# A change to a kernel

A Trainium2 kernel in Tile. Each change is traced through the code before it is run; then its result is given, and at the end why.

## The inputs

From the reference program:

~~~python
D_MODEL = 1024
BATCH = 1
SEQ = 1024
DEPTH = 1
DEC_BATCH = 8
DEC_SEQ = 8
PAST_LEN = 4096
PAGE_SIZE = 128
N_HEADS = 16
N_KV_HEADS = 4
HEAD_DIM = 64
Q_PER_KV = N_HEADS // N_KV_HEADS
ATTN_WIDTH = N_HEADS * HEAD_DIM
KV_WIDTH = N_KV_HEADS * HEAD_DIM
WINDOW = 128
BLOCK = 128
SSM_WIDTH = D_MODEL // 2
SSM_GROUP = 16
SSM_GROUPS = SSM_WIDTH // SSM_GROUP
SSM_STATE = 64
DT_MIN = 1e-3
DT_MAX = 1e-1
D_FF = 2816
IN_WIDTH = ATTN_WIDTH + 2 * KV_WIDTH + SSM_WIDTH + 2 * D_MODEL
SPLIT_POINTS = (
    ATTN_WIDTH,
    ATTN_WIDTH + KV_WIDTH,
    ATTN_WIDTH + 2 * KV_WIDTH,
    ATTN_WIDTH + 2 * KV_WIDTH + SSM_WIDTH,
    ATTN_WIDTH + 2 * KV_WIDTH + SSM_WIDTH + D_MODEL,
)
RMS_EPS = 1e-6
NEG_BIG = -1e30
kernel_name = 'hybrid_swa_sink_s5_macaron_step'
~~~

The reference program's inputs, by name, type and shape:

~~~text
x_prompt: float32 [1, 1024, 1024]
x_sample: float32 [8, 8, 1024]
cache_k_win: float32 [1, 8, 128, 4, 64]
cache_v_win: float32 [1, 8, 128, 4, 64]
state_ssm_re: float32 [1, 8, 32, 64]
state_ssm_im: float32 [1, 8, 32, 64]
ffn_a_norm: float32 [1, 1024]
ffn_a_gate: float32 [1, 1024, 2816]
ffn_a_up: float32 [1, 1024, 2816]
ffn_a_down: float32 [1, 2816, 1024]
mix_norm: float32 [1, 1024]
w_in: float32 [1, 1024, 4096]
attn_sinks: float32 [1, 16]
ssm_lambda_re: float32 [1, 32, 64]
ssm_lambda_im: float32 [1, 32, 64]
ssm_log_dt: float32 [1, 32]
ssm_b_re: float32 [1, 32, 64, 16]
ssm_b_im: float32 [1, 32, 64, 16]
ssm_c_re: float32 [1, 32, 16, 64]
ssm_c_im: float32 [1, 32, 16, 64]
ssm_d: float32 [1, 512]
glu_a: float32 [1, 512, 1024]
glu_b: float32 [1, 512, 1024]
w_out: float32 [1, 1024, 1024]
ffn_b_norm: float32 [1, 1024]
ffn_b_gate: float32 [1, 1024, 2816]
ffn_b_up: float32 [1, 1024, 2816]
ffn_b_down: float32 [1, 2816, 1024]
final_norm: float32 [1024]
~~~

## The kernel

This version passes the check below. Parts that the changes do not touch are left out, as marked.

~~~python
import math
from contextlib import ExitStack
import concourse.bass as bass
import concourse.tile as tile
from concourse import mybir
F32 = mybir.dt.float32
F32R = mybir.dt.float32r
AF = mybir.ActivationFunctionType
OP = mybir.AluOpType
D = 1024
KC = 8
QC = 272
HC = 2 * QC
# ... lines 14 to 16 left out
T = 1088
NB = 43
NG = 32
# ... lines 20 to 55 left out
class Kern:
# ... lines 57 to 60 left out
        s.per = E(tc.tile_pool(name="per", bufs=1))
        s.psum = E(tc.tile_pool(name="psum", bufs=1, space=bass.MemoryType.PSUM))
# ... lines 63 to 65 left out
        s.pending = []
# ... lines 67 to 71 left out
    def bank(s, tag, name):
        return s.psum.tile([128, 512], F32, tag=tag, bufs={"d": 3, "a": 2, "b": 2, "m": 1}[tag], name=name)
    def B(s, shape, name, dt=F32R):
        return s.per.tile(shape, dt, tag="B", bufs=NB, name=name)
    def t(s, name, n=408):
        return s.per.tile([128, n], F32, tag="t", bufs=6, name=name)
    def sm(s, shape, name, dt=F32):
        return s.per.tile(shape, dt, tag="s", bufs=5, name=name)
    def small(s, shape, name, bufs=1):
        return s.per.tile(shape, F32, tag="sm_" + name, bufs=bufs, name=name)
    def dr(s, shape, name):
        return s.dram.tile(shape, F32, name=name)
    def split(s, raw, hi, lo, eng=None):
        s.nc.scalar.activation(hi, raw, AF.Copy)
        (eng or s.nc.vector).tensor_sub(lo, raw, hi.bitcast(F32))
    def mm3(s, ps, ops, every=8, more=False):
        n = 3 * len(ops)
        i = 0
        for wh, wl, xh, xl in ops:
# ... lines 91 to 96 left out
        for _ in range(n):
# ... lines 98 to 105 left out
    def consts(s):
# ... lines 107 to 111 left out
        nc.scalar.activation(one, one, AF.Silu)
        s.id = s.c1[:, C_ID:C_ID + 128]
        s.sgn = s.c1[:, C_SG:C_SG + 1]
        s.gains = s.cst.tile([128, 4, KC], F32, name="gains")
        for i, n in enumerate(("ffn_a_norm", "mix_norm", "ffn_b_norm", "final_norm")):
# ... lines 117 to 127 left out
    def spread(s, c, r, ph):
        ps = s.bank("m", f"rbc{ph}_{c}")
        for i, m in s.tiles_of(c):
            s.nc.tensor.transpose(ps[:, i * 128:i * 128 + m], r[:m, i:i + 1].to_broadcast([m, 128]), s.id[:m, :m])
        return ps
    def h_of(s, c, k, rbc, g, eng=None):
        o, n = CH[c]
        if k not in s.hh:
            s.hh[k], s.hl[k] = s.B([128, T], f"hh{k}"), s.B([128, T], f"hl{k}")
        t = s.t(f"hraw{g}_{c}_{k}")
        s.nc.vector.scalar_tensor_tensor(t[:, :n], s.x[k][:, o:o + n], s.gains[:, g, k:k + 1], rbc[:, :n], op0=OP.mult, op1=OP.mult)
        s.split(t[:, :n], s.hh[k][:, o:o + n], s.hl[k][:, o:o + n], eng or s.nc.gpsimd)
    def hsplit(s, sub, op, raw, eng):
        hi, lo = s.B([128, 4, QC], f"{op}h{sub}"), s.B([128, 4, QC], f"{op}l{sub}")
        s.split(raw, hi, lo, eng)
        s.hop[sub, op] = hi, lo
    def hop_steps(s, sub, R, plain=False):
        V = s.nc.vector
        t = {}
        def get(k):
            return t[k] if k in t else R[k]
        def sum(n, a, b, into):
            def f():
                x = s.B([128, 4, QC], f"{n}raw{sub}", F32) if into is None else get(into)
                V.tensor_sub(x, get(a), get(b))
                t[n] = x
            return f
        def h(n, k):
            return lambda: s.hsplit(sub, n, get(k), V)
        st = [sum("t1", (1, 0), (0, 0), (0, 0)), sum("t2", (1, 1), "t1", None), h("t2", "t2"), h("t1", "t1"),
              sum("t3", (1, 1), (1, 0), (1, 0)), h("t3", "t3"), sum("t4", (0, 1), "t2", "t2"), h("t4", "t4")]
        if not plain:
            st = [h("b11", (0, 0))] + st[:4] + [h("b21", (0, 1))] + st[4:] + [h("b22", (1, 1))]
        return st
    def need_op(s, sub, op):
        while (sub, op) not in s.hop:
            s.pop()
        return s.hop[sub, op]
    def quarters(s, sub):
        return {(e, i): s.B([128, 4, QC], f"raw{e}{i}_{sub}", F32) for e in range(2) for i in range(2)}
    def normed(s, c):
        sub, e = divmod(c - 10, 2)
        o = CH[c][0]
        if e == 0:
            s.R = s.quarters(sub)
        R = s.R
# ... lines 174 to 186 stand in the diff
        xt, w, wr = {}, {}, {}
        def load(i):
            m = 128 if i < 8 else 64
            t = s.B([128, D], f"xt{i}", F32)
            src = s.a["x_prompt"][0, i * 128:(i + 1) * 128, :] if i < 8 else s.a["x_sample"].rearrange("b t d -> (b t) d")
            nc.sync.dma_start(t[:m], src)
            xt[i] = t, m
        def wload(j):
            st = {}
            for n in ("gate", "up"):
                s.wtile(s.a[f"ffn_a_{n}"][0, :, j * 128:(j + 1) * 128], f"{n}c{j}", st, n)
                wr[j, n] = st[n]
                w[j, n] = s.B([128, KC, 128], f"{n}c{j}h"), s.B([128, KC, 128], f"{n}c{j}l")
        def wsplit(j, n, i):
            q = slice(4 * i, 4 * i + 4)
            h, l = w[j, n]
            s.split(wr[j, n][:, q], h[:, q], l[:, q], P)
        for i in range(3):
            load(i)
        wload(0)
        for i in range(3, 5):
            load(i)
        X = [s.B([128, 2, HC], f"x0_{q}", F32) for q in range(4)]
# ... lines 210 to 225 left out
        def tr(ps, c, i, k):
            t, m = xt[i]
            TE.transpose(ps[:, c:c + m], t[:m, k * 128:(k + 1) * 128], s.id[:m, :m])
        T0 = {(0, 0): 0, (0, 1): 2, (1, 0): 4, (1, 1): 6}
        rb, R, bt = {}, {}, {}
        def bc(sub, e):
            i0 = T0[sub, e]
            ps = s.bank("m", f"rbp{sub}{e}")
            for i in range(i0, min(i0 + 3, 9)):
                q, n = grp[i]
                m = xt[i][1]
                TE.transpose(ps[:, (i - i0) * 128:(i - i0) * 128 + m], ms[q][:m, n:n + 1].to_broadcast([m, 128]), s.id[:m, :m])
            o = sub * HC + e * QC - i0 * 128
            rb[sub, e] = ps[:, o:o + QC]
        def raw(sub, e, k):
            if (sub, e, k // 4) not in R:
                R[sub, e, k // 4] = s.B([128, 4, QC], f"raw{e}{k // 4}_{sub}", F32) if sub == 0 else Y[e, k // 4]
            r = R[sub, e, k // 4]
            x = X[k // 2][:, k % 2, e * QC:(e + 1) * QC] if sub == 0 else r[:, k % 4, :]
            V.scalar_tensor_tensor(r[:, k % 4, :], x, s.gains[:, 0, k:k + 1], rb[sub, e], op0=OP.mult, op1=OP.mult)
        def hilo(sub, e, k, lo):
            n = f"b{k // 4 + 1}{e + 1}"
            if (sub, n) not in s.hop:
                s.hop[sub, n] = s.B([128, 4, QC], f"{n}h{sub}"), s.B([128, 4, QC], f"{n}l{sub}")
            h, l = s.hop[sub, n]
            r = R[sub, e, k // 4][:, k % 4, :]
# ... lines 252 to 255 left out
        def spill(sub, q):
            d = s.xd
            if sub == 0:
                nc.sync.dma_start(d[2 * q:2 * q + 2, :, 0:HC].rearrange("k p t -> p k t"), X[q])
            else:
                e, i = divmod(q, 2)
                nc.sync.dma_start(d[4 * i:4 * i + 4, :, HC + e * QC:HC + (e + 1) * QC].rearrange("k p t -> p k t"), Y[e, i])
# ... lines 263 to 277 left out
        s.hop = {}
        ps = [s.bank(t, f"xtr0_{k}") for k, t in enumerate("mdddaabb")]
# ... lines 280 to 304 left out
        hid = {}
        def feed(sub, e):
            out = [lambda: raw(sub, e, 0)]
            for k in range(KC):
                def f(k=k):
                    hilo(sub, e, k, False)
                    if k + 1 < KC:
                        raw(sub, e, k + 1)
                    hilo(sub, e, k, True)
                out.append(f)
# ... lines 315 to 318 left out
        def steps(sub):
            Rq = {(e, i): R[sub, e, i] for e in range(2) for i in range(2)}
            hs[sub] = s.hop_steps(sub, Rq, True)
        def hstep(sub, i):
            return lambda: hs[sub][i]()
        prep = g.prep()
        def nextp():
            next(prep, None)
# ... lines 327 to 329 left out
        todo = {}
        def put(p, *fs):
            todo.setdefault(p, []).extend(fs)
        for k in range(KC - 1):
            put((0, k), f00[k + 2])
        for k in range(KC):
            put((0, k), lambda k=k: xcopy(k, 384, p4[k // 2][:, k % 2 * 256:k % 2 * 256 + 256], A))
        put((0, 1), lambda: wsplit(0, "gate", 1))
        put((0, 2), lambda: wsplit(0, "up", 1), lambda: stats(3))
        put((0, 3), lambda: stats(4), lambda: rstd(1))
        put((0, 7), lambda: bc(0, 1), f01[0], f01[1])
        for k in range(KC - 1):
            put((1, k), f01[k + 2])
        for i, (n, h) in enumerate((("gate", 0), ("up", 0), ("gate", 1), ("up", 1))):
            put((1, 2 * i), lambda n=n, h=h: wsplit(1, n, h))
        for q in range(4):
            put((1, 4 + q), lambda q=q: spill(0, q))
# ... lines 347 to 350 left out
        for k in range(KC):
# ... lines 352 to 359 left out
        for q in range(4):
            put((3, 1), lambda q=q: spill(1, q))
# ... lines 362 to 364 left out
        for k in range(KC - 2):
            put((4, k), f10[k + 3])
        put((4, 7), lambda: bc(1, 1), f11[0], f11[1])
        for k in range(KC - 1):
            put((5, k), f11[k + 2])
        put((4, 0), g.load)
        put((6, 0), lambda: steps(1))
        for i in range(8):
            put((6, i), hstep(1, i))
        for k in range(KC):
# ... lines 375 to 408 stand in the diff
        if m == 0:
            s.sq[c] = s.t(f"sqsum{ph}_{c}")
            nc.scalar.activation(s.sq[c][:, :n], s.x[m][:, o:o + n], AF.Square)
            return
        t = s.t(f"sqt{ph}_{c}_{m}")
        nc.scalar.activation(t[:, :n], s.x[m][:, o:o + n], AF.Square)
        s.sq_flush()
# ... lines 416 to 421 left out
    def norm_steps(s, c, ph, g, raw=None):
        nc = s.nc
        st = {}
        sq = s.sq[c]
        def one():
            ps = s.bank("m", f"ssp{ph}_{c}")
# ... lines 428 to 437 left out
        def h(k):
            s.h_of(c, k, st["rbc"], g)
            if k == KC - 1:
                s.hready = c + 1
        pre = [lambda: None] * 3 + [one] + [lambda: None] * 2 + [two]
        if raw:
            return pre + [lambda k=k: raw(k, st["rbc"]) for k in range(KC)]
        return pre + [lambda k=k: h(k) for k in range(KC)]
    def wtile(s, src, name, st, key):
        r = s.B([128, KC, 128], "r" + name, F32)
        s.nc.sync.dma_start(r, src.rearrange("(k p) f -> p k f", p=128))
        st[key] = r
    def wsplit(s, st, key, shape, name, eng=None):
        hi, lo = s.B(shape, name + "h"), s.B(shape, name + "l")
        s.split(st[key], hi, lo, eng)
        st[key] = hi, lo
    def hops(s, w, c, w2=None):
# ... lines 455 to 466 stand in the diff
        steps = []
        for n in range(N):
            steps += [("P1", n)] + ([("D", n - 1)] if n else []) + [(k, n) for k in ("P6", "P5", "P27")]
        steps.append(("D", N - 1))
        made = {"P1": ("a11",), "D": ("a22", "s4"), "P6": ("s2",), "P5": ("s1",), "P27": ("s3", "a12")}
        def load(n):
            if n >= N:
                return
            j = units[n][0][0]
            st_ = {}
            for w in ("gate", "up"):
                s.wtile(s.a[f"ffn_{ph}_{w}"][0, :, j * 128:(j + 1) * 128], f"{w}{ph}{j}_{n}", st_, w)
            raw[n] = st_["gate"], st_["up"]
# ... lines 480 to 493 left out
        def tasks(i):
# ... lines 495 to 506 left out
            if i + 1 < len(steps):
                kind, n = steps[i + 1]
                if kind in ("P6", "D"):
                    out.append(lambda: sums(kind, n))
            return out
        def prod(ps, n, a, sub, b, more):
            w = ops[n, a]
            bh, bl = s.need_op(sub, b)
            yield from s.mm3(ps[:, :QC], [(w[:, 0, k, :], w[:, 1, k, :], bh[:, k, :], bl[:, k, :]) for k in range(4)], 6, more)
        def half(j, sub):
            if j not in hid:
                hid[j] = s.B([128, T], f"hid{ph}{j}", F32)
            o = sub * HC
            return hid[j][:, o:o + QC], hid[j][:, o + QC:o + HC]
        def p1(n, e):
            j, sub = units[n][e]
            x = s.bank("ab"[n % 2], f"X{ph}{j}_{sub}")
            h1, h2 = half(j, sub)
            st[n, e] = d = {"X": x, "h1": h1, "h2": h2}
            yield from prod(x, n, "a11", sub, "b11", False)
            A.activation(h1, x[:, :QC], AF.Copy)
            yield
        def p6(n, e):
            j, sub = units[n][e]
            d = st[n, e]
            yield from prod(d["X"], n, "s2", sub, "t2", True)
            d["u"] = s.t(f"u{ph}{j}_{sub}")[:, :QC]
            A.activation(d["u"], d["X"][:, :QC], AF.Copy)
            yield
        def p5(n, e):
            j, sub = units[n][e]
            d = st[n, e]
            d["V"] = s.bank("d", f"V{ph}{j}_{sub}")
            yield from prod(d["V"], n, "s1", sub, "t1", False)
            yield
        def p2(n, e):
            j, sub = units[n][e]
            d = st[n, e]
            y = s.bank("d", f"Y{ph}{j}_{sub}")
            yield from prod(y, n, "a12", sub, "b21", False)
            V.tensor_add(d["h1"], d["h1"], y[:, :QC])
            A.activation(d["h1"], d["h1"], AF.Silu)
            yield
        def p7(n, e):
            j, sub = units[n][e]
            d = st[n, e]
            yield from prod(d["X"], n, "s3", sub, "t3", True)
            A.activation(d["h2"], d["V"][:, :QC], AF.Copy)
            V.tensor_add(d["h2"], d["h2"], d["X"][:, :QC])
            yield
        def p4(n, e):
            j, sub = units[n][e]
            d = st[n, e]
            yield from prod(d["X"], n, "a22", sub, "t4", True)
            V.tensor_mul(d["h1"], d["h1"], d["X"][:, :QC])
            yield
        def p3(n, e):
            j, sub = units[n][e]
            d = st[n, e]
            yield from prod(d["V"], n, "s4", sub, "b22", True)
            V.tensor_add(d["u"], d["u"], d["V"][:, :QC])
# ... lines 568 to 574 stand in the diff
            def load(u):
                load(0)
            def prep(u):
                for i in range(-1, LEAD):
                    for f in tasks(i):
                        f()
                        yield
            def main(u):
                s.hop_live = True
                for i, (kind, n) in enumerate(steps):
                    if kind == "P1":
                        load(n + 1)
                    es = range(len(units[n]))
# ... lines 588 to 596 left out
                    for p in parts:
                        for _ in p:
# ... lines 599 to 603 left out
                            yield None if n < N - 1 else "load" if kind in ("P1", "P6") or i < len(steps) - 3 else "open"
                    for f in fs:
                        f()
                s.hop = {}
        return U()
# ... lines 609 to 611 left out
    def d_unit(s, ph, js, last=None):
        nc = s.nc
        stt = {}
        class U:
            st = stt
            def load(u):
                st = u.st
                for j in js:
                    r = s.B([128, D], f"rdown{ph}{j}", F32)
                    nc.sync.dma_start(r, s.a[f"ffn_{ph}_down"][0, j * 128:(j + 1) * 128, :])
                    st[j] = r
                    r = s.B([128, T], f"rhid{ph}{j}", F32)
                    nc.sync.dma_start(r, s.hd[j])
                    s.hid[j] = r
                if js[0] == 0:
                    s.need_x(0)
            def prep(u):
                st = u.st
                eng = s.nc.vector
                for j in js:
                    hi, lo = s.B([128, T], f"hidh{ph}{j}"), s.B([128, T], f"hidl{ph}{j}")
                    s.split(s.hid[j], hi, lo, eng)
                    s.hid[j] = hi, lo
                    yield
                    s.wsplit(st, j, [128, D], f"dn{ph}{j}", eng)
                    yield
            def one(u, m, c):
# ... lines 639 to 641 left out
                ps = s.bank("ddadb"[u.n % 5], f"psd{ph}{js[0]}_{m}_{c}")
                yield from s.mm3(ps[:, :n], [(st[j][0][:, m * 128:(m + 1) * 128], st[j][1][:, m * 128:(m + 1) * 128],
                                              s.hid[j][0][:, o:o + n], s.hid[j][1][:, o:o + n]) for j in js])
                xs = s.need_x(m)[:, o:o + n]
                nc.vector.scalar_tensor_tensor(xs, ps[:, :n], 0.5, xs, op0=OP.mult, op1=OP.add)
            def main(u):
                if last is None:
                    order = [(0, 0), (0, 1), (1, 0), (1, 1), (0, 2), (1, 2)] + [(m, c) for m in range(2, KC) for c in range(3)]
                    for i, (m, c) in enumerate(order):
                        yield from u.one(m, c)
                        if i % 2:
                            yield
                    return
                for c in range(3):
                    for m in range(KC):
                        yield from u.one(m, c)
                        s.sq_add(c, m, last[0])
                        yield
                    s.sq_flush()
                    s.pending += s.norm_steps(c, *last)
        return U()
    def last_unit(s, ph, js):
        nc = s.nc
        V, A, TE = nc.vector, nc.scalar, nc.tensor
        u = s.d_unit(ph, js)
        st = u.st
        xt, rs = {}, {}
        def main():
            rs["g"] = s.B([128, D], "gfin", F32)
            nc.sync.dma_start(rs["g"], s.a["final_norm"].unsqueeze(0).to_broadcast([128, D]))
            def trans(i):
                o, m = i * 128, 128 if i < 8 else 64
                xt[i] = s.B([128, D], f"xf{i}", F32)
                for hf in range(2):
                    ps = s.bank("ab"[hf], f"xft{i}_{hf}")
                    for q in range(4):
                        TE.transpose(ps[:m, q * 128:(q + 1) * 128], s.x[hf * 4 + q][:, o:o + m], s.id)
                    A.activation(xt[i][:m, hf * 512:(hf + 1) * 512], ps[:m], AF.Copy)
            trans(0)
            yield
            for i in range(9):
# ... lines 683 to 687 left out
                for hf in range(2):
                    sl = slice(hf * 512, hf * 512 + 512)
                    ps = s.bank("d", f"psl{i}_{hf}")
                    yield from s.mm3(ps[:m], [(s.hid[j][0][:, o:o + m], s.hid[j][1][:, o:o + m], st[j][0][:, sl], st[j][1][:, sl]) for j in js])
                    V.scalar_tensor_tensor(x[:m, sl], ps[:m], 0.5, x[:m, sl], op0=OP.mult, op1=OP.add)
                    jk = s.sm([128, 512], f"jk{i}_{hf}")
                    A.activation(jk[:m], x[:m, sl], AF.Square, accum_out=two[:m, hf:hf + 1])
                    if hf == 0 and i:
                        out(i - 1)
                    if hf:
# ... lines 698 to 705 left out
        def out(i):
            o, m = i * 128, 128 if i < 8 else 64
            x = xt[i]
            dst = s.o[0][0, o:o + 128, :] if i < 8 else s.o[1].rearrange("b t d -> (b t) d")
            for hf in range(2):
                sl = slice(hf * 512, hf * 512 + 512)
                V.scalar_tensor_tensor(x[:m, sl], x[:m, sl], rs[i][:m], rs["g"][:m, sl], op0=OP.mult, op1=OP.mult)
                (nc.sync, nc.scalar)[hf].dma_start(dst[:, sl], x[:m, sl])
        u.main = main
        return u
    def ssm_setup(s):
        nc, a = s.nc, s.a
        V, A = nc.vector, nc.scalar
        s.tab1, s.tab2, s.tab3 = s.dr([NG, 128, 320], "tab1"), s.dr([NG, 128, 256], "tab2"), s.dr([NG, 128, 256], "tab3")
        kpad = s.dr([16, NG, 256], "kpad")
        prm, ae, inp = s.B([128, 34, 32], "prm", F32), s.B([128, T], "ae", F32), s.B([128, 2, 512], "ssmin", F32)
        s.keep = s.small([128, 3, 32], "keep")
        free = list(range(34))
        def P():
            return prm[:, free.pop(0), :]
# ... lines 726 to 734 stand in the diff
        def load_part(q):
# ... lines 736 to 751 stand in the diff
            nc.tensor.transpose(ps[:, i * 32:(i + 1) * 32], lam[:, i, :], s.id[:32, :32])
        lr, li, dt, mg, ang = P(), P(), P(), P(), P()
        V.tensor_copy(lr, ps[:, 0:32])
        V.tensor_copy(li, ps[:, 32:64])
        yield
        e, c, p0 = P(), P(), P()
        V.memset(e, EULER)
# ... lines 759 to 762 left out
        nc.gpsimd.tensor_tensor(p0, e, ldt, op=OP.pow)
        for _ in range(4):
            yield
        V.scalar_tensor_tensor(c, ldt, ECORR, p0, op0=OP.mult, op1=OP.mult)
# ... lines 767 to 784 left out
        hf, z, s2, c2, sn, cs = P(), P(), P(), P(), P(), P()
        V.tensor_scalar(hf, r, 0.5, None, op0=OP.mult)
        V.tensor_mul(z, hf, hf)
# ... lines 788 to 793 left out
        V.scalar_tensor_tensor(s2, s2, 1.0, hf, op0=OP.add, op1=OP.mult)
        V.tensor_scalar(c2, c2, 1.0, None, op0=OP.add)
        V.scalar_tensor_tensor(sn, s2, 2.0, c2, op0=OP.mult, op1=OP.mult)
# ... lines 797 to 799 left out
        V.tensor_scalar(t8, ang, 8.0, None, op0=OP.mult)
        p8, q8 = turns(t8)
        yield
        V.tensor_scalar(rhi, p8, M14, None, op0=OP.add)
        V.tensor_scalar(rhi, rhi, M14, None, op0=OP.subtract)
# ... lines 805 to 807 left out
        V.scalar_tensor_tensor(c, ld, ECORR, p1, op0=OP.mult, op1=OP.mult)
# ... lines 809 to 822 left out
        den, rd, nr, fr, fi, t1, t2 = hf, z, s2, c2, sn, cs, ang
# ... lines 824 to 828 left out
        V.tensor_scalar(nr, ar, 1.0, None, op0=OP.subtract)
# ... lines 830 to 840 left out
        def bc(x, n):
            return x.unsqueeze(1).to_broadcast([128, n, 32])
# ... lines 843 to 859 left out
        V.tensor_scalar(EI, EI, sg, None, op0=OP.mult)
        V.tensor_scalar(AR, AR, ns, None, op0=OP.mult)
# ... lines 862 to 864 left out
        for q in range(8):
            g0 = 4 * q
            it = inp[:, q % 2, :]
            gs = slice(g0, g0 + 4)
            def coef(x, lo, hi):
                n = hi - lo
                return x[:, lo:hi, gs].rearrange("p t g -> p g t").unsqueeze(3).to_broadcast([128, 4, n, 16])
            def chan(x, n):
                return x.rearrange("p (g c) -> p g c", g=4).unsqueeze(2).to_broadcast([128, 4, n, 16])
            pc = s.bank("m", f"cT{q}")
# ... lines 875 to 881 left out
            V.tensor_mul(W, coef(EI, 0, 8), chan(bsw, 8))
            yield
            V.tensor_add(S, S, W)
            yield
            yield
            pv = s.bank("m", f"vl{q}")
            for g in range(4):
# ... lines 889 to 896 stand in the diff
            yield
# ... lines 898 to 904 stand in the diff
            for g in range(4):
                nc.tensor.matmul(pk[:16, g * 128:(g + 1) * 128], S[:, g, 0, :], C[:, g, 0:8, :].rearrange("p t c -> p (t c)"), start=True, stop=True)
            ks = s.sm([16, 4, 128], f"ks{q}")
            A.activation(ks, pk[:16].rearrange("p (g x) -> p g x", g=4), AF.Copy)
            dg = s.small([16, 4, 16], "dg", 2)
# ... lines 910 to 916 stand in the diff
            yield
# ... lines 918 to 924 stand in the diff
            ph, kk = s.sm([128, 4, 128], f"ph{q}"), s.sm([128, 4, 128], f"kk{q}")
            kc = s.sm([128, 4, 128], f"kc{q}")
            iob = io.unsqueeze(1).to_broadcast([128, 4, 128])
            lo = s.sm([128, 4, 128], f"lo{q}")
            V.tensor_mul(ph, iob, rhi[:, gs].unsqueeze(2).to_broadcast([128, 4, 128]))
            V.tensor_mul(lo, iob, rlo[:, gs].unsqueeze(2).to_broadcast([128, 4, 128]))
            yield
            V.tensor_add(kk, ph, lo)
            V.tensor_scalar(kk, kk, 1.0 / PI2, MAG, op0=OP.mult, op1=OP.add)
            yield
            V.tensor_scalar(kc, kk, MAG, C14, op0=OP.subtract, op1=OP.mult)
            V.tensor_scalar(kk, kk, MAG, PI2 - C14, op0=OP.subtract, op1=OP.mult)
            yield
            V.tensor_sub(ph, ph, kc)
            V.tensor_sub(lo, lo, kk)
            yield
            V.tensor_add(ph, ph, lo)
            V.tensor_scalar(ph, ph, PIC, -PIC, op0=OP.min, op1=OP.max)
            yield
            A.activation(kk, ph, AF.Sin, scale=0.5)
            A.activation(kk, kk, AF.Square)
# ... lines 946 to 956 stand in the diff
        for j in range(4):
            u = s.B([128, 8, 136], f"U{j}", F32)
            for r in range(8):
                s.nc.sync.dma_start(u[r * 16:(r + 1) * 16], s.ud[j * 128:(j + 1) * 128, 7 - r, :].rearrange("(g c) b -> c g b", c=16))
            s.U.append(u)
    def state_load(s):
        nc, a = s.nc, s.a
        s.hz = s.B([128, T], "hz", F32)
# ... lines 965 to 974 left out
    def state_in(s):
        nc = s.nc
        h, z, w = s.h0r
        ps = s.bank("m", "h0T")
        for i in range(4):
            nc.tensor.transpose(ps[:, i * 128:(i + 1) * 128], h[:, i, :], s.id)
        nc.scalar.activation(z[:, :, 0:8], ps[:, 0:256].rearrange("p (b g) -> p g b", g=NG), AF.Copy)
        nc.scalar.activation(w, ps[:, 256:512].rearrange("p (b g) -> p g b", g=NG), AF.Copy)
# ... lines 983 to 986 left out
    def tab_load(s, i):
        g, n = s.batches[i]
        t1, t2, t3 = (s.B([128, n, w], f"tab{x}_{i}", F32) for x, w in ((1, 320), (2, 256), (3, 256)))
        for t, d in ((t1, s.tab1), (t2, s.tab2), (t3, s.tab3)):
            s.nc.sync.dma_start(t, d[g:g + n].rearrange("g p x -> p g x"))
        s.tabs[i] = t1, t2, t3
    def ssm_core(s):
        nc = s.nc
        V, A = nc.vector, nc.scalar
        s.yd = s.dr([128, NG, 136], "yd")
        batches, tabs, load = s.batches, s.tabs, s.tab_load
        st = {}
        def u(g):
            return s.U[g // 8][:, g % 8, :]
        def front(i):
            g, n = batches[i]
            t1, _, t3 = tabs[i]
            pv, pw = s.bank("a", f"sv{i}"), s.bank("b", f"sw{i}")
# ... lines 1005 to 1020 left out
            for j in range(n):
                V.tensor_tensor_scan(G3[:, j, :], s.keep[:, 0, g + j:g + j + 1].to_broadcast([128, 128]), x3[:, j, :], initial=0.0, op0=OP.mult, op1=OP.add)
# ... lines 1023 to 1046 left out
        for _ in range(10):
# ... lines 1048 to 1062 left out
        V = nc.vector
        f = s.fend
        ps = s.bank("m", "endp")
# ... lines 1066 to 1081 left out
        ps = s.bank("m", "ends_p")
# ... lines 1083 to 1090 left out
    def u_unit(s, ms):
        nc = s.nc
        st = {}
        class U:
            def load(u):
                for m in ms:
                    s.wtile(s.a["w_in"][0, :, 1536 + m * 128:1664 + m * 128], f"wu{m}", st, m)
            def prep(u):
                for m in ms:
                    s.wsplit(st, m, [128, KC, 128], f"wu{m}")
                    yield
            def main(u):
                ur = {}
                for c, (o, n) in ((c, CH[c]) for c in CP):
                    s.need_h(c)
                    if ms[-1] == 3:
                        for k in range(3 * c, min(3 * c + 3, KC)):
                            nc.sync.dma_start(s.xd[k], s.x[k])
                    for m in ms:
                        ps = s.bank("d", f"psu_{m}_{c}")
                        yield from s.mm3(ps[:, :n], s.hops(st[m], c))
                        if c == 0:
                            ur[m] = s.B([128, 8, 136], f"ur{m}", F32)
                        dst = ur[m].rearrange("p s b -> p b s")
                        np_ = n if c < 2 else 256
                        nc.scalar.activation(dst[:, 8 + o // 8:8 + (o + np_) // 8, :], ps[:, :np_].rearrange("p (b s) -> p b s", s=8), AF.Copy)
                        if c == 2:
                            nc.scalar.activation(dst[:, 0:8, :], ps[:, 256:320].rearrange("p (b s) -> p b s", s=8), AF.Copy)
                            nc.sync.dma_start(s.ud[m * 128:(m + 1) * 128], ur[m])
                        yield
                if ms[-1] == 3:
                    s.state_load()
                    s.batches, s.tabs = [(g, min(3, NG - g)) for g in range(0, NG, 3)], {}
                    s.tab_load(0)
                    s.tab_load(1)
                    s.load_u()
        return U()
    def kv_unit(s):
        nc = s.nc
        st = {}
        class U:
            def load(u):
                for q in range(4):
                    r = s.B([128, 2, 512], f"rkv{q}", F32)
                    nc.sync.dma_start(r, s.a["w_in"][0, q * 256:(q + 1) * 256, 1024:1536].rearrange("(k p) f -> p k f", p=128))
                    st[q] = r
            def prep(u):
                for q in range(4):
                    s.wsplit(st, q, [128, 2, 512], f"wkv{q}")
                    yield
            def main(u):
                for i in range(9):
                    o, m = i * 128, 128 if i < 8 else 64
                    ps = s.bank("d", f"pskv{i}")
                    yield from s.mm3(ps[:m], [(s.hh[k][:, o:o + m], s.hl[k][:, o:o + m], st[k // 2][0][:, k % 2, :], st[k // 2][1][:, k % 2, :]) for k in range(KC)])
                    kv = s.sm([128, 512], f"kv{i}")
                    nc.scalar.activation(kv[:m], ps[:m], AF.Copy)
                    nc.sync.dma_start(s.kvd[o:o + m], kv[:m])
                    if i == 7:
                        for j in range(2):
                            nc.sync.dma_start(s.o[2 + j][0, 0].rearrange("w g d -> w (g d)"), kv[:, j * 256:(j + 1) * 256])
                    if i == 8:
                        for j in range(2):
                            nc.sync.dma_start(s.o[4 + j][0, :, 120:128].rearrange("b t g d -> b t (g d)"), kv[:m, j * 256:(j + 1) * 256])
                    yield
                for j, n in enumerate(("cache_k_win", "cache_v_win")):
                    nc.sync.dma_start(s.o[4 + j][0, :, 0:120], s.a[n][0, :, 8:128])
        return U()
    def col_unit(s, col, name, evac, end=None):
        st = {}
        class U:
            def load(u):
                s.wtile(s.a["w_in"][0, :, col:col + 128], name, st, 0)
            def prep(u):
                s.wsplit(st, 0, [128, KC, 128], name)
                yield
            def main(u):
                for c, (o, n) in ((c, CH[c]) for c in CP):
                    ps = s.bank("d", f"ps{name}_{c}")
                    yield from s.mm3(ps[:, :n], s.hops(st[0], c))
                    evac(c, o, n, ps)
                    yield
                if end:
                    end()
# ... lines 1175 to 1182 left out
    def ga_unit(s, f):
        def evac(c, o, n, ps):
            A = s.nc.scalar
# ... lines 1186 to 1190 left out
    def q_unit(s, f):
        g, pair = divmod(f, 2)
        def evac(c, o, n, ps):
            A, V = s.nc.scalar, s.nc.vector
# ... lines 1195 to 1239 left out
    def attn_period(s, g):
        nc = s.nc
        V, A, TE = nc.vector, nc.scalar, nc.tensor
        KH, KL = s.B([128, D], f"KH{g}"), s.B([128, D], f"KL{g}")
        for hf in range(2):
# ... lines 1245 to 1310 left out
    def attn_late(s, g, i, sm):
        nc = s.nc
        V, A, TE = nc.vector, nc.scalar, nc.tensor
# ... lines 1314 to 1352 left out
        for _ in range(3):
# ... lines 1354 to 1373 left out
    def attn_sample(s):
        nc, a = s.nc, s.a
        V, A, TE = nc.vector, nc.scalar, nc.tensor
        kn, kc = s.kn, s.kc
        vn, KN = kn[0:64, 512:768], kn[:, 768:1024].rearrange("p (g k) -> p g k", g=4)
        KT, P, PT, Z = {}, {}, {}, {}
        at = s.sm([128, 8, 8, 8], "sat")
# ... lines 1381 to 1429 left out
        ps = s.bank("b", "knT")
# ... lines 1431 to 1472 left out
    def glu_unit(s, m):
        nc = s.nc
        V, A = nc.vector, nc.scalar
        st = {}
        class U:
            def load(u):
                r = s.B([128, 2, 4, 128], f"rglu{m}", F32)
                for i, n in enumerate(("glu_a", "glu_b")):
                    nc.sync.dma_start(r[:, i], s.a[n][0, :, m * 128:(m + 1) * 128].rearrange("(k p) f -> p k f", p=128))
                st[0] = r
                st["ts"], st["m1"] = s.B([128, T], f"tsl{m}", F32), s.B([128, T], f"m1l{m}", F32)
                nc.sync.dma_start(st["ts"], s.tsd[m])
                nc.sync.dma_start(st["m1"], s.m1d[m])
            def prep(u):
                s.wsplit(st, 0, [128, 2, 4, 128], f"wglu{m}")
                g3 = st["m1"][:, D:T].rearrange("p (b t) -> p b t", t=8)
                V.scalar_tensor_tensor(g3, g3, 1.0, s.sat[:, :, m, :], op0=OP.add, op1=OP.mult)
                yield
            def main(u):
                wh, wl = st[0]
                if m % 2 == 0:
                    for i in range(2):
                        s.mh[i, m // 2] = tuple(s.B([128, 2, HC], f"m{p}{i}_{m}") for p in "hl")
                for c in CQ:
                    o, n = CH[c]
                    pb, pa = s.bank("b", f"glb{m}_{c}"), s.bank("a", f"gla{m}_{c}")
                    r = s.t(f"glr{m}_{c}")
                    for i, ps in ((1, pb), (0, pa)):
                        yield from s.mm3(ps[:, :n], [(wh[:, i, k, :], wl[:, i, k, :], s.yh[k][:, o:o + n], s.yl[k][:, o:o + n]) for k in range(4)], 6)
                        if i:
                            A.activation(r[:, :n], ps[:, :n], AF.Tanh, scale=0.5)
                        yield
                    V.scalar_tensor_tensor(r[:, :n], r[:, :n], 1.0, pa[:, :n], op0=OP.add, op1=OP.mult)
                    V.scalar_tensor_tensor(r[:, :n], st["ts"][:, o:o + n], 1.0, r[:, :n], op0=OP.add, op1=OP.mult)
                    V.scalar_tensor_tensor(r[:, :n], r[:, :n], 0.5, st["m1"][:, o:o + n], op0=OP.mult, op1=OP.add)
                    s.split(r[:, :n], *s.merged(m, c))
# ... lines 1509 to 1523 left out
    def x_spill(s):
        for k in range(KC):
            s.nc.sync.dma_start(s.xd[k], s.x[k])
    def wo_unit(s, ms, last=None):
        nc = s.nc
        st = {}
        class U:
            def load(u):
                for m in ms:
                    s.wtile(s.a["w_out"][0, :, m * 128:(m + 1) * 128], f"wo{m}", st, m)
            def prep(u):
                for m in ms:
                    s.wsplit(st, m, [128, KC, 128], f"wo{m}")
                    yield
            def main(u):
                for c in CQ:
                    o, n = CH[c]
                    for m in ms:
                        ps = s.bank("d", f"pso{m}_{c}")
                        wh, wl = st[m]
                        yield from s.mm3(ps[:, :n], [(wh[:, k, :], wl[:, k, :], *s.merged(k, c)) for k in range(KC)])
                        xs = s.x[m][:, o:o + n]
                        nc.vector.scalar_tensor_tensor(xs, ps[:, :n], 0.5, xs, op0=OP.mult, op1=OP.add)
                        s.sq_add(c, m, "o")
                        yield
                    s.sq_flush()
                    if last:
                        last(c)
        return U()
# ... lines 1553 to 1564 left out
    def drain_side(s):
        if s.side is not None:
            for _ in s.side:
                pass
            s.side = None
    def run_units(s, units):
        units = list(units)
        N = len(units)
        loaded = set()
        def load(i):
            if i < N and i not in loaded:
                loaded.add(i)
                units[i].load()
        for i, u in enumerate(units):
            free = not getattr(u, "long", False)
            p = None
            for step, tok in enumerate(u.main()):
                free = free or tok == "open"
                if tok == "load":
                    load(i + 1)
                if free:
                    if p is None:
                        load(i + 1)
                        if not any(getattr(v, "long", False) for v in units[i:i + 2]):
                            load(i + 2)
                        p = units[i + 1].prep() if i + 1 < N else iter(())
                    elif step >= 2:
                        next(p, None)
                s.tick()
            for _ in p:
                pass
            if hasattr(u, "end"):
                u.end()
    def ffn_units(s, ph, last):
# ... lines 1599 to 1604 stand in the diff
        return out
def at(u, before=None, after=None):
    if before:
        main = u.main
        def run():
            before()
            yield from main()
        u.main = run
# ... lines 1613 to 1615 left out
def body(ctx, tc, a, o):
    s = Kern(ctx, tc, a, o)
    s.consts()
    s.ud, s.xd, s.kvd = s.dr([512, 8, 136], "ud"), s.dr([KC, 128, T], "xd"), s.dr([T, 512], "kvd")
    s.tsd, s.m1d = s.dr([KC, 128, T], "tsd"), s.dr([KC, 128, T], "m1d")
    s.hd = s.dr([NFF, 128, T], "hd")
# ... lines 1622 to 1628 left out
        def f():
            s.drain_side()
            s.side, s.rate, s.acc = gen(), rate, -lead
            if lead:
                next(s.side)
        return f
    units = s.ffn_units("a", ("f", 1))
    at(units[1], before=side(s.ssm_setup, 0.5, 12.0))
# ... lines 1637 to 1640 left out
    at(units[-1], before=mix_begin)
    def mix_first():
        s.poprate = 2.0
    units += [at(s.u_unit((0, 1)), before=mix_first), s.u_unit((2, 3)), at(s.kv_unit(), before=side(s.ssm_core, 1.1))]
    gs = [s.gs_unit(m) for m in range(KC)]
    units += gs[:3]
    q = [s.q_unit(f) for f in range(KC)]
    ga = [s.ga_unit(f) for f in range(KC)]
# ... lines 1649 to 1652 left out
    at(q[0], before=attn_begin)
    units += q[:2]
    for g in range(4):
        def period(g=g):
            if g < 3:
                yield from s.attn_period(g)
                return
            yield from s.attn_finish()
            yield from s.attn_sample()
            s.y_load()
            yield from s.attn_period(3)
            yield from s.attn_finish()
            yield from s.y_split()
        blk = [ga[2 * g], ga[2 * g + 1]] + (q[2 * g + 2:2 * g + 4] if g < 3 else gs[3:])
        at(blk[0], before=side(period, 0.8 if g < 3 else 1.3))
        units += blk
    def merge_begin():
        s.drain_side()
    glu = [s.glu_unit(m) for m in range(KC)]
    at(glu[0], before=merge_begin)
    at(glu[6], before=s.x_reload)
    units += glu
    units += [s.wo_unit((m,)) for m in range(5)]
# ... lines 1676 to 1686 left out
def kernel(**inputs):
# ... lines 1688 to 1697 left out
    for i, shape in enumerate(_OUTS):
        outs.append(nc.dram_tensor(f"out_{i}_dram", shape, F32, kind="ExternalOutput").ap())
# ... lines 1700 to 1703 left out
~~~

## The check

Each version is built for the chip and then run in the instruction-level simulator with its race detector on. The run must end, and the outputs must be finite and agree with the reference within bounds. A version can fail by a data race, a semaphore race, a deadlock, NaN or inf, wrong values, a read of memory that it has not written, or a refusal by the build. The simulator fills memory that was never written with NaN and refuses most reads of bytes that still belong to an earlier tile. Tile gives a tile its slot at its first write; tiles of one tag take their slots in the order in which the code first writes them, while other ready work may be reordered; a deadlock over slots is found when the kernel is built. The race detector takes semaphore waits and drains, with what follows from them, as order. Queue order serves between TensorE's matmuls and transposes, except in the row-tile case below; on another engine it does not order a compute instruction's write after an earlier compute instruction's read, whatever the distance. It also counts as data races, when nothing orders them, two engines on one PSUM bank and 32-partition quadrant, reads included; two matmuls from different row tiles of one tiling mode into one bank and quadrant; and two Pool instructions in which different Q7 cores both read or both write the same 16 partitions, the cores being counted from each operand's start partition. A wait on an engine's compute instruction covers its earlier compute instructions. Most reads of SBUF or PSUM bytes last written under another tensor's name are refused, padding included.

## Change 1, to the kernel above

~~~diff
--- before.py
+++ after.py
@@ -174,13 +174,14 @@
         def raw(k, rbc):
             s.nc.vector.scalar_tensor_tensor(R[e, k // 4][:, k % 4, :], s.x[k][:, o:o + QC], s.gains[:, 2, k:k + 1], rbc[:, :QC], op0=OP.mult, op1=OP.mult)
         s.pending += s.norm_steps(c, "o", 2, raw)
+        if sub and e:
+            def spill():
+                s.x_spill()
+                s.x = {}
+            s.pending.append(spill)
+        s.pending += [lambda: s.hsplit(sub, f"b1{e + 1}", R[e, 0], s.nc.vector), lambda: s.hsplit(sub, f"b2{e + 1}", R[e, 1], s.nc.vector)]
         if e:
-            if sub:
-                def spill():
-                    s.x_spill()
-                    s.x = {}
-                s.pending.append(spill)
-            s.pending += s.hop_steps(sub, R)
+            s.pending += s.hop_steps(sub, R, True)
     def start(s, g):
         nc = s.nc
         V, A, TE, P = nc.vector, nc.scalar, nc.tensor, nc.gpsimd
@@ -375,34 +376,13 @@
             for _ in range(2):
                 put((5, k), nextp)
                 put((7, k), nextp)
-        def main():
-            p = 0
-            for sub in range(2):
-                for j in range(2):
-                    for e in range(2):
-                        pg, pu = (s.bank("ab"[p % 2], f"{x}c{j}_{sub}{e}") for x in "gu")
-                        for k in range(KC):
-                            xh, xl = (t[:, k % 4, :] for t in s.hop[sub, f"b{k // 4 + 1}{e + 1}"])
-                            for ps, n in ((pg, "gate"), (pu, "up")):
-                                wh, wl = (t[:, k, :] for t in w[j, n])
-                                for i, (l, r) in enumerate(((wh, xh), (wl, xh), (wh, xl))):
-                                    TE.matmul(ps[:, :QC], l, r, start=k == 0 and i == 0, stop=k == KC - 1 and i == 2)
-                            for f in todo.get((p, k), ()):
-                                f()
-                        if j not in hid:
-                            hid[j] = s.B([128, T], f"hidc{j}", F32)
-                        o = sub * HC + e * QC
-                        h = hid[j][:, o:o + QC]
-                        A.activation(h, pg[:, :QC], AF.Silu)
-                        V.tensor_mul(h, h, pu[:, :QC])
-                        if e:
-                            nc.sync.dma_start(s.hd[j, :, sub * HC:(sub + 1) * HC], hid[j][:, sub * HC:(sub + 1) * HC])
-                        p += 1
-                for n in ("b12",):
-                    del s.hop[sub, n]
-            for _ in prep:
-                pass
-        main()
+        def before(p, k):
+            for f in todo.get((p, k), ()):
+                f()
+        for _ in s.plain("a", w, hid, before):
+            pass
+        for _ in prep:
+            pass
     def sq_add(s, c, m, ph):
         nc = s.nc
         o, n = CH[c]
@@ -455,12 +435,66 @@
         o, n = CH[c]
         h, l = w
         return [(h[:, k, :], l[:, k, :], s.hh[k][:, o:o + n], s.hl[k][:, o:o + n]) for k in range(KC)]
+    def plain(s, ph, w, hid, before=None):
+        TE = s.nc.tensor
+        p = 0
+        for sub in range(2):
+            for j in range(2):
+                for e in range(2):
+                    pg, pu = (s.bank("ab"[p % 2], f"{x}c{ph}{j}_{sub}{e}") for x in "gu")
+                    for k in range(KC):
+                        xh, xl = (t[:, k % 4, :] for t in s.need_op(sub, f"b{k // 4 + 1}{e + 1}"))
+                        for ps, n in ((pg, "gate"), (pu, "up")):
+                            wh, wl = (t[:, k, :] for t in w[j, n])
+                            for i, (l, r) in enumerate(((wh, xh), (wl, xh), (wh, xl))):
+                                TE.matmul(ps[:, :QC], l, r, start=k == 0 and i == 0, stop=k == KC - 1 and i == 2)
+                        if before:
+                            before(p, k)
+                        yield None if p < 5 else "load" if p < 6 else "open"
+                    if j not in hid:
+                        hid[j] = s.B([128, T], f"hidc{ph}{j}", F32)
+                    o = sub * HC + e * QC
+                    h = hid[j][:, o:o + QC]
+                    s.nc.scalar.activation(h, pg[:, :QC], AF.Silu)
+                    s.nc.vector.tensor_mul(h, h, pu[:, :QC])
+                    if e:
+                        s.nc.gpsimd.dma_start(s.hd[j, :, sub * HC:(sub + 1) * HC], hid[j][:, sub * HC:(sub + 1) * HC])
+                    p += 1
+            del s.hop[sub, "b12"]
+    def plain_unit(s, ph):
+        w, wr, hid = {}, {}, {}
+        class U:
+            long = True
+            def load(u):
+                s.hop = {}
+                u.more(0)
+            def more(u, j):
+                st = {}
+                for n in ("gate", "up"):
+                    s.wtile(s.a[f"ffn_{ph}_{n}"][0, :, j * 128:(j + 1) * 128], f"{n}c{ph}{j}", st, n)
+                    wr[j, n] = st[n]
+            def split(u, j, n, i):
+                if not i:
+                    w[j, n] = s.B([128, KC, 128], f"{n}c{ph}{j}h"), s.B([128, KC, 128], f"{n}c{ph}{j}l")
+                q = slice(4 * i, 4 * i + 4)
+                h, l = w[j, n]
+                s.split(wr[j, n][:, q], h[:, q], l[:, q])
+            def prep(u):
+                for i in range(2):
+                    for n in ("gate", "up"):
+                        u.split(0, n, i)
+                        yield
+            def main(u):
+                u.more(1)
+                def before(p, k):
+                    if p == 0 and k in (4, 5, 6, 7):
+                        u.split(1, ("gate", "up")[k % 2], k // 2 - 2)
+                yield from s.plain(ph, w, hid, before)
+        return U()
     def g_stage(s, ph):
         nc = s.nc
         V, A, P = nc.vector, nc.scalar, nc.gpsimd
         units = [[(j, 0), (j, 1)] for j in range(2, NFF)]
-        if ph == "b":
-            units = [[(j, h)] for h in range(2) for j in range(2)] + units
         N = len(units)
         raw, ops, st, hid = {}, {}, {}, {}
         LEAD = 3
@@ -568,7 +602,7 @@
             A.activation(d["u"], d["u"], AF.Silu)
             V.tensor_mul(d["h2"], d["h2"], d["u"])
             o = sub * HC
-            nc.sync.dma_start(s.hd[j, :, o:o + HC], hid[j][:, o:o + HC])
+            nc.gpsimd.dma_start(s.hd[j, :, o:o + HC], hid[j][:, o:o + HC])
             yield
         class U:
             long = True
@@ -726,9 +760,9 @@
         lam = s.sm([32, 2, 128], "lam")
         for i, n in enumerate(("ssm_lambda_re", "ssm_lambda_im")):
             for h in range(2):
-                nc.sync.dma_start(lam[:, i, h * 64:(h + 1) * 64], a[n][0])
+                nc.gpsimd.dma_start(lam[:, i, h * 64:(h + 1) * 64], a[n][0])
         ldt = P()
-        nc.sync.dma_start(ldt, a["ssm_log_dt"].to_broadcast([128, NG]))
+        nc.gpsimd.dma_start(ldt, a["ssm_log_dt"].to_broadcast([128, NG]))
         dT = s.small([16, NG], "dT")
         with nc.allow_non_contiguous_dma(reason="one value per channel"):
             nc.gpsimd.dma_start(dT, a["ssm_d"][0].rearrange("(g c) -> c g", c=16))
@@ -736,16 +770,16 @@
             t = inp[:, q % 2, :]
             g0 = 4 * q
             for dst, hf, n in ((0, 0, "ssm_b_re"), (0, 1, "ssm_b_im"), (64, 0, "ssm_b_im"), (64, 1, "ssm_b_re")):
-                nc.sync.dma_start(t[hf * 64:(hf + 1) * 64, dst:dst + 64].rearrange("n (g c) -> n g c", g=4),
+                nc.gpsimd.dma_start(t[hf * 64:(hf + 1) * 64, dst:dst + 64].rearrange("n (g c) -> n g c", g=4),
                                   a[n][0, g0:g0 + 4].rearrange("g n c -> n g c"))
             for dst, n in ((128, "ssm_c_re"), (192, "ssm_c_im"), (256, "ssm_c_im"), (320, "ssm_c_re")):
-                nc.sync.dma_start(t[0:64, dst:dst + 64], a[n][0, g0:g0 + 4].rearrange("g c n -> (g c) n"))
+                nc.gpsimd.dma_start(t[0:64, dst:dst + 64], a[n][0, g0:g0 + 4].rearrange("g c n -> (g c) n"))
         load_part(0)
         load_part(1)
         z = s.sm([16, 512], "zero")
         nc.gpsimd.memset(z, 0.0)
         for q in range(8):
-            nc.sync.dma_start(kpad[:, 4 * q:4 * q + 4, 0:128], z.rearrange("c (g x) -> c g x", g=4))
+            nc.gpsimd.dma_start(kpad[:, 4 * q:4 * q + 4, 0:128], z.rearrange("c (g x) -> c g x", g=4))
         yield
         ps = s.bank("m", "lamT")
         for i in range(2):
@@ -889,8 +923,8 @@
                 nc.tensor.transpose(pv[:, g * 128:(g + 1) * 128], S[:, g].rearrange("p s c -> p (s c)"), s.id)
             vl = s.sm([128, 4, 128], f"vls{q}")
             A.activation(vl, pv.rearrange("p (g x) -> p g x", g=4), AF.Copy)
-            nc.sync.dma_start(s.tab1[gs, :, 0:128].rearrange("g p x -> p g x"), vl)
-            nc.sync.dma_start(s.tab1[gs, :, 128:192].rearrange("g p x -> p g x"), vl[:, :, 0:64])
+            nc.gpsimd.dma_start(s.tab1[gs, :, 0:128].rearrange("g p x -> p g x"), vl)
+            nc.gpsimd.dma_start(s.tab1[gs, :, 128:192].rearrange("g p x -> p g x"), vl[:, :, 0:64])
             yield
             C, W = s.sm([128, 4, 9, 16], f"C{q}"), s.sm([128, 4, 9, 16], f"W2{q}")
             V.tensor_mul(C, coef(AR, 0, 9), chan(cc, 9))
@@ -898,7 +932,7 @@
             V.tensor_mul(W, coef(AI, 0, 9), chan(csw, 9))
             yield
             V.tensor_add(C, C, W)
-            nc.sync.dma_start(s.tab1[gs, :, 192:320].rearrange("g p x -> p g x"), C[:, :, 1:9, :].rearrange("p g t c -> p g (t c)"))
+            nc.gpsimd.dma_start(s.tab1[gs, :, 192:320].rearrange("g p x -> p g x"), C[:, :, 1:9, :].rearrange("p g t c -> p g (t c)"))
             yield
             yield
             pk = s.bank("m", f"k{q}")
@@ -910,7 +944,7 @@
             V.tensor_mul(dg, s.id[0:16, 0:16].unsqueeze(1).to_broadcast([16, 4, 16]), dT[:, gs].unsqueeze(2).to_broadcast([16, 4, 16]))
             yield
             V.tensor_add(ks[:, :, 0:16], ks[:, :, 0:16], dg)
-            nc.sync.dma_start(kpad[:, gs, 128:256], ks)
+            nc.gpsimd.dma_start(kpad[:, gs, 128:256], ks)
             yield
             C2, W = s.sm([128, 4, 8, 16], f"D{q}"), s.sm([128, 4, 8, 16], f"W3{q}")
             V.tensor_mul(C2, coef(AI, 1, 9), chan(cc, 8))
@@ -918,7 +952,7 @@
             V.tensor_mul(W, coef(AR, 1, 9), chan(csw, 8))
             yield
             V.tensor_sub(C2, C2, W)
-            nc.sync.dma_start(s.tab2[gs, :, 0:128].rearrange("g p x -> p g x"), C2.rearrange("p g t c -> p g (t c)"))
+            nc.gpsimd.dma_start(s.tab2[gs, :, 0:128].rearrange("g p x -> p g x"), C2.rearrange("p g t c -> p g (t c)"))
             yield
             if q + 2 < 8:
                 load_part(q + 2)
@@ -946,11 +980,11 @@
             A.activation(ph, ph, AF.Sin, scale=ns)
             yield
             V.tensor_scalar(kk, kk, -2.0, 1.0, op0=OP.mult, op1=OP.add)
-            nc.sync.dma_start(s.tab3[gs, :, 0:128].rearrange("g p x -> p g x"), kk)
-            nc.sync.dma_start(s.tab3[gs, :, 128:256].rearrange("g p x -> p g x"), ph)
+            nc.gpsimd.dma_start(s.tab3[gs, :, 0:128].rearrange("g p x -> p g x"), kk)
+            nc.gpsimd.dma_start(s.tab3[gs, :, 128:256].rearrange("g p x -> p g x"), ph)
             yield
         for r in range(8):
-            nc.sync.dma_start(s.tab2[:, r * 16:(r + 1) * 16, 128:256].rearrange("g c x -> c g x"), kpad[:, :, 16 + 16 * r:144 + 16 * r])
+            nc.gpsimd.dma_start(s.tab2[:, r * 16:(r + 1) * 16, 128:256].rearrange("g c x -> c g x"), kpad[:, :, 16 + 16 * r:144 + 16 * r])
         yield
     def load_u(s):
         s.U = []
@@ -1599,6 +1633,8 @@
         s.hid = {}
         cuts = (0, 2, 5, 8, 11, 14, 17, 19, 22)
         out = [s.g_stage(ph)]
+        if ph == "b":
+            out.insert(0, s.plain_unit(ph))
         js = [tuple(range(a, b)) for a, b in zip(cuts, cuts[1:])]
         out += [s.d_unit(ph, j) for j in js[:-1]]
         out.append(s.d_unit(ph, js[-1], last) if last else s.last_unit(ph, js[-1]))
~~~

### Trace

1. Hunks in order.
 - `normed`: `b11`/`b21` splits queue after e=0, `b12`/`b22` after e=1. The spill moves before the latter, and `hop_steps(..., True)` follows. Tag "B" gains a `b12` pair per sub.
 - `start`: the local `main` becomes a loop over `s.plain("a", ...)`.
 - New `plain` and `plain_unit`: banks "a"/"b", "B" tiles for weights and hid, `hd` rows 0 and 1.
 - `g_stage`: phase "b" units start at j=2; the `hd` store goes to the gpsimd queue.
 - `ssm_setup`: its loads and stores move from sync to gpsimd (`lam`, `ldt`, `inp`, `kpad`, `tab1..3`).
 - `ffn_units`: `plain_unit` goes before the g stage in phase "b".

2. `normed` values. In `hop_steps`, t1 is `(1,0)-(0,0)` written into `(0,0)`, and t3 is `(1,1)-(1,0)` written into `(1,0)`. Could `b11` or `b12` then be split from overwritten data? The pending order is raws e=0, `b11`, `b21`, raws e=1, (spill), `b12`, `b22`, then the steps. Both originals are split before either overwrite. t4 overwrites only t2, whose pair was made at `h("t2","t2")`. The captured `R`, `e`, `sub` are locals of each call, so there is no late binding. Values close.

3. The spill. `s.x = {}` now runs before the `b12` split. That split reads `R[1,0]`, not x, and all raws of c=13 precede the spill, so no later queued entry reads `s.x`. The down units fetch x with `s.need_x(m)`. Closed.

4. Phase "a" through `plain`. Old order: six matmuls per k, the todo list, then the evacuation. The new loop keeps it: matmuls, `before(p, k)`, yield. `need_op` replaces an index; the entries were made by `hilo` as before, so `s.pop()` has no reason to run. `del s.hop[sub, "b12"]` is the same deletion. The yields are discarded and `prep` is drained afterwards, as before.

5. PSUM in `plain`. p=0 takes both "a" banks for pg and pu, p=1 both "b", p=2 "a" again after its Silu and multiply. One group per bank, opened with `start=k == 0 and i == 0`, 24 matmuls each, 272 columns ≤ 512. The operands span 128 partitions, so no row tiles differ. Tile orders the readers. In phase "b" `wo` uses "d" and the norms use "m". Operands are `B` tiles with default F32R, written by `split` (in phase "a" the moving pairs by `hilo`). Closed.

6. `plain_unit` lifecycle. Does `s.hop = {}` in `load` destroy live pairs? In `run_units`, load(i+2) happens early in the last-but-one unit before it (neither of the two is long). Phase "b" pairs come from `normed`, apparently called by the final wo unit's `last(c)`, which is later (the call itself is left out). The phase "a" pairs were already dropped at the g stage's end. The weight prep runs during the final wo unit, 4 yields, and any remainder is drained by `for _ in p`. So `w[0, n]` exists before p=0.

7. Weights for j=1. `u.more(1)` loads them. At p=0: k=4 gate i=0, k=5 up i=0, k=6 gate i=1, k=7 up i=1 (`k // 2 - 2` gives 0,0,1,1). Each i=0 call creates the pair, and both halves are written. First use is p=2. No unwritten bytes.

8. Tokens. p<5 gives None, p=5 "load", so `g.load` runs once; p=6,7 "open", so `p` becomes `g.prep()` and advances up to 15 times, then is drained. `p` is therefore not None at the drain. `load(i + 2)` is blocked by `long`. Closed.

9. "B" slots, limit 43, in program order during `plain` of phase "b". Before the spill: sub 0 pairs 16, x 8, sub 1 raws 4, `b11`/`b21` of sub 1 4, w0 4, raw weights of j=1 2, w1 4: 42. At k=7 the raws die, and hid 0 makes 41. Is it too many after the spill? Worst case at p=3: 16 + 8 (sub 1 b pairs) + 8 (w) + 2 (hid) = 34. Add four raws and t2raw: 39. The t2 pair makes 41 and the t1 pair 43; `(0,0)` dies, 42. The t3 subtraction frees `(1,1)`, its pair makes 43, `(1,0)` dies. The t4 subtraction frees `(0,1)`, its pair makes 43. It just fits.

10. At p=5 the sub 0 `b12` pair is gone (last read p=3, k=3), so the same peak is 41, and the two g raws make 43. At p=6 w0 and hid 0 are dead: 14 + 16 + 4 + 1 + 2 = 37, leaving 6 for g operands. Phase "a" makes 16 prep advances at p=5 on top of 14 + 8 + 4 + 8 + 2 + 2 = 38, leaving 5, so 15 advances need at most 5. Fits.

11. Slots during the final wo unit: merged operands of one sub 8, x 8, its weights perhaps 6, w0 4, sub 0 pairs 16, then sub 1 raws. If the queue were popped completely by c=13, this would exceed 43: 42 + 2 raws. The last wo unit's `ms` and `tick` are left out. The old g prep held raws and several operand tiles at the same point, where w0 now takes 4, so the pressure is partly traded. This stays open as the main doubt; no overflow can be derived from the printed lines.

12. DMA queue moves. Each moved transfer is DRAM↔SBUF or DRAM→DRAM with equal F32 types and none transposes, so the Trainium skill's restriction of plain transposes to SP/ACT does not bite. Innermost runs are contiguous (16, 64, 128 elements or more). The largest in runs, `tab1`, `tab2` and `tab3`, have 512. PSUM is never an operand. The skill's warning about VectorE 2-port modes starving software descriptors costs time, not correctness.

13. Ordering of those moves. The zero memset of `z` by Pool precedes its DMA, and `kpad` writes precede the `tab2` copies. The skill says two DMAs on one queue are not ordered without a completion wait; these are DRAM tiles, so Tile emits that wait by its access history. The `hd` stores are likewise read by `rhid` loads on sync through the tracked tile. Could a Pool-queue DMA waiting on hid block Pool work that hid needs? Every such producer is earlier in program order, so no cycle follows.

14. Coverage of `hd`. `plain` stores j=0,1 for both subs after e=1, when both 272-column parts are written; the g stage stores j=2..21. Each row is written before the down unit that loads it reads. `del s.hop[1, "b12"]` finds the entry that p=5 requested. The g stage then finds `b11`, `b21`, `b22`, t1..t4.

15. Weighing: the riskiest new demand is the `b12` pairs plus plain weights in 43 slots. Inside `plain` it closes at exactly 43. The wo-time overlap with the pending queue is the possible deadlock, not established. Values, banks and queues close. The forecast is a pass.

Verdict before the run: it passes the check (chance of passing: 72 in 100).

### Result

The version passed the check.

## Why change 1 passed

A near version deadlocked:

~~~text
DeadlockException: Deadlock detected!
Tile s2b0_16957 (needed by I-16958, InstActivation from kernel.py::535) is waiting for a slot of tag 'B' of pool 'per' (bufs=43); all of that tag's slots are held by a11b0_16905, b11h0_16607, b11h1_16907, b11l0_16608, b11l1_16908, b12h0_16725, b12l0_16726, b21h0_16623, b21h1_16911, b21l0_16624, b21l1_16912, b22h0_16741, b22l0_16742, gatecb0h_16435, gatecb0l_16436, gatecb1h_16928, gatecb1l_16929, raw00_1_16747, raw01_1_16748, rgateb2_0_16412, rgatecb1_16877, rupb2_0_16414, rupcb1_16879, t1h0_16774, t1l0_16775, t2h0_16762, t2l0_16763, t3h0_16790, t3l0_16791, t4h0_16804, t4l0_16805, upcb0h_16448, [cut]
[cut]
~~~

From that version to this one:

~~~diff
--- before.py
+++ after.py
@@ -175,5 +175,4 @@
             s.nc.vector.scalar_tensor_tensor(R[e, k // 4][:, k % 4, :], s.x[k][:, o:o + QC], s.gains[:, 2, k:k + 1], rbc[:, :QC], op0=OP.mult, op1=OP.mult)
         s.pending += s.norm_steps(c, "o", 2, raw)
-        s.pending += [lambda: s.hsplit(sub, f"b1{e + 1}", R[e, 0], s.nc.vector), lambda: s.hsplit(sub, f"b2{e + 1}", R[e, 1], s.nc.vector)]
         if sub and e:
             def spill():
@@ -181,4 +180,5 @@
                 s.x = {}
             s.pending.append(spill)
+        s.pending += [lambda: s.hsplit(sub, f"b1{e + 1}", R[e, 0], s.nc.vector), lambda: s.hsplit(sub, f"b2{e + 1}", R[e, 1], s.nc.vector)]
         if e:
             s.pending += s.hop_steps(sub, R, True)
@@ -451,5 +451,5 @@
                         if before:
                             before(p, k)
-                        yield
+                        yield None if p < 5 else "load" if p < 6 else "open"
                     if j not in hid:
                         hid[j] = s.B([128, T], f"hidc{ph}{j}", F32)
@@ -461,9 +461,9 @@
                         s.nc.gpsimd.dma_start(s.hd[j, :, sub * HC:(sub + 1) * HC], hid[j][:, sub * HC:(sub + 1) * HC])
                     p += 1
-                    yield
             del s.hop[sub, "b12"]
     def plain_unit(s, ph):
         w, wr, hid = {}, {}, {}
         class U:
+            long = True
             def load(u):
                 s.hop = {}
~~~

The riskiest place is tag "B" with `bufs=43` during p=0 of `plain`, when sub 0's pairs, j=1's weights and sub 1's early splits are all live. What keeps the g stage out of that window is `long = True` and `yield None if p < 5 else "load" if p < 6 else "open"`. `run_units` then starts with `free` false, skips `load(i + 2)` in the last wo unit, loads g at p=5 and starts `g.prep()` at p=6.

The near version has neither line. Its g weights are loaded a unit early, and prep advances from step 2. The message shows both: `rgateb2_0_16412` and `rupb2_0_16414` precede `gatecb0h_16435`, and `a11b0_16905` is held while `s2b0_16957` waits. `gatecb1h_16928` places this at p=0 after k=4's split.

The visible list has 32 holders. The cut rest is likely `upcb0l`, the `upcb1` pair and eight x tiles, which makes 43. Without the three g tiles the same moment would hold 40. The rule comes from the message and the pool code: a tile's first write waits for a free slot. Tile found this cycle while building, so no program reached a chip.

The trace in hindsight. Step 8 decided it: the tokens and "`load(i + 2)` is blocked by `long`". Steps 9 and 10 give it numbers, and the recount agrees: 42 before the spill is the likely 40 above plus the two later raws, and p=6 holds 37. Step 11 rested on left-out lines (`tick`, the last wo unit's call) and left a deadlock open; the pass settles that none occurs there. Step 10's "need at most 5" leans on the other phase's prep rather than on g's own task lines, which are left out. Step 8 did not say what an early `g.prep()` would cost; the near version shows it.

To carry over. When a new unit joins a look-ahead scheduler over a nearly full slot tag, check from which step the next unit's load and prep may run, including a load two units ahead, and add their tiles to the live count at that step.
